# A change to a kernel

A Trainium2 kernel in Tile for eight cores. Each change is traced through the code before it is run; then its result is given, and at the end why.

## The inputs

From the reference program:

~~~python
D_MODEL = 1024
BATCH = 1
SEQ = 512
DEPTH = 1
HEAD_DIM = 64
FOX_HEADS = 8
SB_HEADS = 8
FOX_WIDTH = FOX_HEADS * HEAD_DIM
SB_WIDTH = SB_HEADS * HEAD_DIM
MIX_WIDTH = FOX_WIDTH + SB_WIDTH
IN_COLS = 3 * FOX_WIDTH + FOX_HEADS + 3 * SB_WIDTH
Q_BLOCK = 128
FORGET_BIAS_INIT = 3.0
N_EXPERTS = 32
TOP_K = 4
D_FF = D_MODEL
SWIGLU_LIMIT = 7.0
SWIGLU_ALPHA = 1.702
EXPERT_BLOCK = 128
NORM_EPS = 1e-5
kernel_name = "hybrid_fox_stickbreak_moe_layer"
_drawn_inputs = setup_float32
def setup_float32(seed: int = 0) -> dict:
    key = jax.random.key(0)
    ks = jax.random.split(key, 16)
    f32 = jnp.float32
    nrm = lambda k, shp, s: jax.random.normal(k, shp, f32) * s
    return {
        "x": nrm(ks[0], (BATCH, SEQ, D_MODEL), 1.0),
        "attn_norm_g": 1.0 + nrm(ks[1], (D_MODEL,), 0.02),
        "w_in": nrm(ks[2], (D_MODEL, IN_COLS), D_MODEL ** -0.5),
        "b_forget": FORGET_BIAS_INIT + nrm(ks[3], (FOX_HEADS,), 0.1),
        "fox_out_g": 1.0 + nrm(ks[4], (FOX_WIDTH,), 0.02),
        "sb_out_g": 1.0 + nrm(ks[5], (SB_WIDTH,), 0.02),
        "w_out": nrm(ks[6], (MIX_WIDTH, D_MODEL), MIX_WIDTH ** -0.5),
        "ffn_norm_g": 1.0 + nrm(ks[7], (D_MODEL,), 0.02),
        "w_router": nrm(ks[8], (D_MODEL, N_EXPERTS), D_MODEL ** -0.5),
        "b_router": nrm(ks[9], (N_EXPERTS,), 0.01),
        "w_gate_up": nrm(ks[10], (N_EXPERTS, D_MODEL, 2 * D_FF), D_MODEL ** -0.5),
        "b_gate_up": nrm(ks[11], (N_EXPERTS, 2 * D_FF), 0.01),
        "w_down": nrm(ks[12], (N_EXPERTS, D_FF, D_MODEL), D_FF ** -0.5),
        "b_down": nrm(ks[13], (N_EXPERTS, D_MODEL), 0.01),
        "final_norm_g": 1.0 + nrm(ks[14], (D_MODEL,), 0.02),
    }
def setup_float32(seed=0):
    import zlib
    import numpy as np
    out = dict(_drawn_inputs(seed))
    spreads = {}
    factors = {'b_gate_up': 8.0, 'b_down': 8.0, 'final_norm_g': 2.881}
    for name, (base, spread) in spreads.items():
        noise = np.random.default_rng([zlib.crc32(name.encode()), seed]).standard_normal(out[name].shape)
        drawn = base * np.exp(spread * noise) if base else spread * noise
        out[name] = __import__('jax').numpy.asarray(drawn.astype(out[name].dtype))
    for name, factor in factors.items():
        out[name] = (out[name] * factor).astype(out[name].dtype)
    return out
def setup_inputs():
    return {k: jnp.asarray(v).astype(jnp.bfloat16) for k, v in setup_float32(0).items()}
~~~

## The kernel

This version passes the check below. Lines that stand in the diff are not repeated here, as marked.

~~~python
# ... lines 1 to 6 stand in the diff
D = 1024
S = 512
KT = 8
C = 128
NE = 4
# ... lines 12 to 18 stand in the diff
    return {
        "b_forget": (CORES,),
        "w_gate_up": (CORES, None, None),
# ... lines 22 to 27 stand in the diff
    x = ins["x"]
    pid = nc.partition_id()
    def copy(eng, o, i):
        if eng == "a":
            nc.scalar.copy(o, i)
        else:
            nc.vector.tensor_copy(o, i)
    with (
        tc.sbuf_pool(name="pers", bufs=1) as pers,
        tc.sbuf_pool(name="ring", bufs=RING) as ring,
        tc.psum_pool(name="ps", bufs=2) as ps,
    ):
        def psum(tag, shape, dt=F32, name=None):
            return ps.tile(shape, dt, tag=tag, name=name or f"ps_{tag}")
        def const(name, n, base_val, fill, op, base, cm, step, dt=BF16):
            t = pers.tile([128, n], dt, name=name)
            nc.gpsimd.memset(t[:], base_val)
            nc.gpsimd.affine_select(
                out=t[:], in_=t[:], compare_op=op, fill=fill, base=base,
                pattern=[[step, n]], channel_multiplier=cm,
# ... lines 48 to 89 stand in the diff
        wr = pers.tile([128, KT, 32], BF16, name="wr")
        bd = pers.tile([32, D], BF16, name="bd")
# ... lines 92 to 308 stand in the diff
            h2T = at.tile([128, KT, 64], F32, name="h2T")
            nc.vector.tensor_copy(h2T[:], htp[:])
            lgp = psum("C", [64, 32], name="lgp")
            for kt in range(KT):
                nc.tensor.matmul(lgp[:], h2T[:, kt, :], wrf[:, kt, :], start=kt == 0, stop=kt == KT - 1)
            lg = at.tile([64, 32], F32, name="lg")
            nc.vector.tensor_tensor(lg[:], lgp[:], br[:], ALU.add)
            t8 = at.tile([64, 8], F32, name="t8")
# ... lines 317 to 322 stand in the diff
            mr = at.tile([64, 32], F32, name="mr")
# ... lines 324 to 331 stand in the diff
            nc.vector.reciprocal(gs[:], gs[:])
            nc.vector.tensor_scalar(gt[:], gt[:], gs[:], None, ALU.mult)
            nc.vector.tensor_copy(pay[:, D:D + 32], gt[:])
            nc.vector.tensor_tensor(pay[:, D + 32:D + 64], gt[:], pay[:, D:D + 32], ALU.subtract)
            with tc.collective(replica_groups=GROUPS, shared_outs=[h2all[:]], sems=1) as cc:
                (s0,) = cc.sems
                inc = cc.remote_dma_broadcast_einops(
                    h2all[:], pay[:], remote_sem=s0, repeat="R (i j) d -> S (R j) i d", sizes={"i": 4, "j": 16})
                cc.wait_inc(s0, inc, acquire=[h2all[:]])
            gtp = psum("C", [32, 64], BF16, name="gtp")
            nc.tensor.transpose(gtp[:], pay[:, D:D + 32], ident[0:64, 0:64])
            gT = at.tile([32, 64], BF16, name="gT")
            nc.vector.tensor_copy(gT[:], gtp[:])
            for hf in range(2):
# ... lines 346 to 351 stand in the diff
            ghl = mo.tile([128, 4, 2, NE], BF16, name="ghl")
            nc.vector.tensor_copy(
                ghl[:], h2all[:, :, D:D + 64].rearrange("p i (h e) -> p i h e", h=2)[:, :, :, bass.ds(pid * NE, NE)])
# ... lines 355 to 361 stand in the diff
            slot = mo.tile([128, 4, NE], F32, name="slot")
            nc.vector.scalar_tensor_tensor(slot[:], rk[:], 1.0, mk[:], ALU.add, ALU.mult)
            nc.vector.tensor_scalar(slot[:], slot[:], -1.0, None, ALU.add)
            recv = [mo.tile([128, 4, D], BF16, name=f"recv{k}") for k in range(2)]
            send = mo.tile([128, 4, D], BF16, name="send")
            ys = []
            pts = []
            def combine(es, k):
                with tc.collective(replica_groups=GROUPS, shared_outs=[recv[k][:]], sems=4) as cc:
                    for i in range(4):
                        for hf in range(2):
                            op = psum("D", [128, 512], name="sc")
                            for m, e in enumerate(es):
                                nc.tensor.matmul(op[:], pts[e][:, i * 128:(i + 1) * 128],
                                                 ys[e][:, hf * 512:(hf + 1) * 512],
                                                 start=m == 0, stop=m == len(es) - 1)
                            copy("v" if hf else "a", send[:, i, hf * 512:(hf + 1) * 512], op[:])
                    incs = []
                    for i in range(4):
                        incs.append(cc.remote_dma_broadcast_einops(
                            recv[k][:, i, :], send[:, i, :], remote_sem=cc.sems[i], rearrange="R (S j) d -> S (R j) d"))
                    for i in range(4):
                        cc.wait_inc(cc.sems[i], incs[i], acquire=[recv[k][:, i, :]])
# ... lines 385 to 391 stand in the diff
                    for d4 in range(4):
                        dt = hf * 4 + d4
                        for i in range(4):
                            nc.tensor.matmul(xp[:, d4, :], h2all[:, i, dt * 128:(dt + 1) * 128], oh[:, i, :],
                                             start=i == 0, stop=i == 3)
                    copy("v" if hf else "a", xT[:, hf * 4:hf * 4 + 4, :], xp[:])
                gsp = psum("D", [C, 2], name="gsp")
                for i in range(4):
                    nc.tensor.matmul(gsp[:], oh[:, i, :], ghl[:, i, :, e], start=i == 0, stop=i == 3)
                gsl = mo.tile([C, 1], F32, tag="gsl", bufs=2, name="gsl")
                nc.vector.tensor_reduce(gsl[:], gsp[:], AX.X, ALU.add)
                nc.vector.tensor_scalar(gsl[:], gsl[:], 1.0 / 1.702, None, ALU.mult)
                ptp = psum("D", [C, 4, 128], BF16, name="ptp2")
                for i in range(4):
                    nc.tensor.transpose(ptp[:, i, :], oh[:, i, :], ident[:])
                pt = mo.tile([C, S], BF16, name=f"pt{e}")
                copy("a", pt[:], ptp[:].rearrange("p a b -> p (a b)"))
                pts.append(pt)
                acts = mo.tile([128, 8, C], BF16, tag="acts", bufs=2, name="acts")
                for f in range(8):
                    wt = gu_t[e][f]
                    gp = psum("B", [128, 2, C], name="gp")
                    for gu in range(2):
                        for kt in range(KT):
                            nc.tensor.matmul(gp[:, gu, :], wt[:, kt, gu:256:2], xT[:, kt, :],
                                             start=kt == 0, stop=kt == KT - 1)
                    ix = e * 8 + f
                    gg = mo.tile([128, C], BF16, tag="gg", bufs=3, name="gg")
                    nc.vector.tensor_scalar(gg[:], gp[:, 0, :], bgT[:, ix:ix + 1], 7.0, ALU.add, ALU.min)
                    uu = mo.tile([128, C], BF16, tag="uu", bufs=3, name="uu")
                    nc.vector.tensor_scalar(uu[:], gp[:, 1, :], buT[:, ix:ix + 1], 8.0, ALU.add, ALU.min)
                    sg = mo.tile([128, C], BF16, tag="sg", bufs=3, name="sg")
                    nc.scalar.activation(sg[:], gg[:], ACT.Silu, scale=1.702)
                    nc.vector.scalar_tensor_tensor(acts[:, f, :], uu[:], -6.0, sg[:], ALU.max, ALU.mult)
                y = mo.tile([C, D], BF16, name=f"y{e}")
                yps = [psum("C", [C, 512], name="yp0"), psum("C", [C, 512], name="yp1")]
                for f in range(8):
                    for hf in range(2):
                        nc.tensor.matmul(yps[hf][:], acts[:, f, :],
                                         dn_t[e][f // 2][:, f % 2, hf * 512:(hf + 1) * 512],
                                         start=f == 0, stop=f == 7)
                nc.scalar.activation(y[:, 0:512], yps[0][:], ACT.Copy, scale=gsl[:])
                nc.vector.tensor_scalar(y[:, 512:1024], yps[1][:], gsl[:], None, ALU.mult)
                ys.append(y)
                if e == 2:
                    combine([0, 1, 2], 0)
                if e == 3:
                    combine([3], 1)
            acc = [psum("A", [64, 512], name="acc0"), psum("A", [64, 512], name="acc1")]
            n = 0
            for k in range(2):
                for i in range(4):
                    for hf in range(2):
                        nc.tensor.matmul(acc[hf][:], sel[:, i, :], recv[k][:, i, hf * 512:(hf + 1) * 512],
                                         start=n == 0, stop=n == 7)
                    n += 1
            for hf in range(2):
                nc.vector.tensor_tensor(x1[:, hf * 512:(hf + 1) * 512], acc[hf][:], x1[:, hf * 512:(hf + 1) * 512], ALU.add)
# ... lines 450 to 456 stand in the diff
            with tc.collective(replica_groups=GROUPS, shared_outs=[fin[:]], sems=1) as cc:
                (s0,) = cc.sems
                inc = cc.remote_dma_broadcast_einops(fin[:], res[:], remote_sem=s0, repeat="R p d -> S p R d")
                cc.wait_inc(s0, inc, acquire=[fin[:]])
            for i in range(4):
                nc.sync.dma_start(
                    out=out[0, i * 128:(i + 1) * 128, :].rearrange("(r j) d -> j r d", j=16),
                    in_=fin[i * 16:(i + 1) * 16, :, :])
~~~

## The check

Each version is built for the chip and then run in the instruction-level simulator with its race detector on. The run must end, and the outputs must be finite and agree with the reference within bounds. A version can fail by a data race, a semaphore race, a deadlock, NaN or inf, wrong values, a read of memory that it has not written, or a refusal by the build. The simulator fills memory that was never written with NaN and refuses most reads of bytes that still belong to an earlier tile. Tile gives a tile its slot at its first write; tiles of one tag take their slots in the order in which the code first writes them, while other ready work may be reordered; a deadlock over slots is found when the kernel is built. The race detector takes semaphore waits and drains, with what follows from them, as order. Queue order serves between TensorE's matmuls and transposes, except in the row-tile case below; on another engine it does not order a compute instruction's write after an earlier compute instruction's read, whatever the distance. It also counts as data races, when nothing orders them, two engines on one PSUM bank and 32-partition quadrant, reads included; two matmuls from different row tiles of one tiling mode into one bank and quadrant; and two Pool instructions in which different Q7 cores both read or both write the same 16 partitions, the cores being counted from each operand's start partition. A wait on an engine's compute instruction covers its earlier compute instructions. Most reads of SBUF or PSUM bytes last written under another tensor's name are refused, padding included.

## Change 1, to the kernel above

~~~diff
--- before.py
+++ after.py
@@ -1,6 +1,9 @@
+import ml_dtypes
+import numpy as np
 from concourse import bass, mybir
 F32 = mybir.dt.float32
 BF16 = mybir.dt.bfloat16
+F32R = mybir.dt.float32r
 ALU = mybir.AluOpType
 ACT = mybir.ActivationFunctionType
 AX = mybir.AxisListType
@@ -12,7 +15,9 @@
 EPS = 1e-5
 NEG = -1.0e30
 GROUPS = [list(range(8))]
-RING = 25
+RING = 23
+DEPTH = 3
+CT = 1410
 PAY = D + 64
 CORES = ("core_a", "core_b", "hbm")
 def input_shard_spec():
@@ -22,6 +27,22 @@
         "b_gate_up": (CORES, None),
         "w_down": (CORES, None, None),
     }
+def _const_table():
+    t = np.zeros((128, CT), np.float32)
+    p = np.arange(128)[:, None]
+    f = np.arange(128)[None, :]
+    t[:, 0:128] = np.where(f > p, NEG, 0.0)
+    t[:, 128:256] = np.where(p >= f, NEG, 0.0)
+    t[:, 256:384] = p < f
+    t[:, 384:512] = f
+    for i in range(4):
+        for j in range(16):
+            t[j::16, 512 + i * 64 + i * 16 + j] = 1.0
+    t[0:64, 768] = 1.0
+    t[64:128, 769] = 1.0
+    t[:, 770:1282] = p <= np.arange(512)[None, :]
+    t[:, 1282:1410] = -1.0 * (p >= f)
+    return t.astype(ml_dtypes.bfloat16)
 def kernel(tc, ins, outs):
     nc = tc.nc
     out = outs[0]
@@ -48,42 +69,21 @@
             )
             return t
         mhalf = pers.tile([128, 4], F32, name="mhalf")
+        def rsqrt(o, i, n, eps):
+            p, f = i.shape[0], i.shape[1]
+            nc.vector.tensor_scalar(o, i, 1.0 / n, eps, ALU.mult, ALU.add)
+            nc.gpsimd.tensor_tensor(o, o, mhalf[0:p, 0:f], ALU.pow)
+        vec = pers.tile([32, 128], BF16, name="vec")
+        nc.vector.memset(vec[:], 0.0)
+        ident = const("ident", 128, 0.0, 1.0, ALU.not_equal, 0, 1, -1)
         nc.gpsimd.memset(mhalf[:], -0.5)
-        def rsqrt(o, i, eps):
-            p, n = i.shape[0], i.shape[1]
-            nc.vector.tensor_scalar(o, i, eps, None, ALU.add)
-            nc.gpsimd.tensor_tensor(o, o, mhalf[0:p, 0:n], ALU.pow)
-        ident = const("ident", 128, 0.0, 1.0, ALU.not_equal, 0, 1, -1)
-        nident = const("nident", 128, 0.0, -1.0, ALU.not_equal, 0, 1, -1)
-        identf = const("identf", 128, 0.0, 1.0, ALU.not_equal, 0, 1, -1, F32)
-        mfox = const("mfox", 128, 0.0, NEG, ALU.is_ge, 0, 1, -1)
-        msb = const("msb", 128, 0.0, NEG, ALU.is_gt, 0, -1, 1)
-        m01 = const("m01", 128, 1.0, 0.0, ALU.is_gt, 0, -1, 1)
-        uext = const("uext", 512, 1.0, 0.0, ALU.is_ge, 0, -1, 1)
-        nl = const("nl", 128, -1.0, 0.0, ALU.is_ge, 0, 1, -1)
-        ust = const("ust", 128, 1.0, 0.0, ALU.is_gt, 0, -1, 1)
-        nones = pers.tile([128, 128], BF16, name="nones")
-        nc.gpsimd.memset(nones[:], -1.0)
-        ones = pers.tile([128, 128], BF16, name="ones")
-        nc.gpsimd.memset(ones[:], 1.0)
-        ind = pers.tile([128, 2], BF16, name="ind")
-        nc.gpsimd.memset(ind[:], 0.0)
-        nc.gpsimd.memset(ind[0:64, 0:1], 1.0)
-        nc.gpsimd.memset(ind[64:128, 1:2], 1.0)
-        iota = pers.tile([128, C], F32, name="iota")
-        nc.gpsimd.iota(iota[:], [[1, C]], base=0, channel_multiplier=0,
-                       allow_small_or_imprecise_dtypes=True)
-        sel = pers.tile([128, 4, 64], BF16, name="sel")
-        nc.gpsimd.memset(sel[:], 0.0)
-        for i in range(4):
-            for r in range(8):
-                nc.gpsimd.affine_select(
-                    out=sel[:, i, i * 16:(i + 1) * 16], in_=sel[:, i, i * 16:(i + 1) * 16],
-                    compare_op=ALU.not_equal, fill=1.0, base=-16 * r,
-                    pattern=[[-1, 16]], channel_multiplier=1,
-                )
-        vec = pers.tile([32, 128], BF16, name="vec")
-        nc.gpsimd.memset(vec[:], 0.0)
+        ctab = nc.inline_tensor(_const_table(), name="ctab")
+        ct = pers.tile([128, CT], BF16, name="ct")
+        mfox, msb = ct[:, 0:128], ct[:, 128:256]
+        ust, iotab = ct[:, 256:384], ct[:, 384:512]
+        sel = ct[:, 512:768].rearrange("p (i m) -> p i m", i=4)
+        ind = ct[:, 768:770]
+        xt = [None] * 4
         bgu = pers.tile([32, 256], BF16, name="bgu")
         bft = pers.tile([128, 1], BF16, name="bft")
         xo = pers.tile([64, D], BF16, name="xo")
@@ -92,217 +92,255 @@
         br = pers.tile([64, 32], BF16, name="br")
         g2b = pers.tile([64, D], BF16, name="g2b")
         gfb = pers.tile([64, D], BF16, name="gfb")
+        vecT = pers.tile([128, 32], F32, name="vecT")
+        bgT = pers.tile([128, 32], F32, name="bgT")
+        buT = pers.tile([128, 32], F32, name="buT")
+        ones = pers.tile([128, 128], BF16, name="ones")
+        identf = pers.tile([128, 128], F32, name="identf")
+        identr = pers.tile([128, 128], F32R, name="identr")
+        uext = pers.tile([128, 512], F32R, name="uext")
+        nl = pers.tile([128, 128], F32R, name="nl")
+        nones = pers.tile([128, 128], F32R, name="nones")
         h2all = pers.tile([128, 4, PAY], BF16, name="h2all")
-        y_send = pers.tile([128, 4, 128], BF16, name="y_send")
-        y_recv = pers.tile([16, 8, 4, 128], BF16, name="y_recv")
         pay = pers.tile([64, PAY], BF16, name="pay")
         x1 = pers.tile([64, D], F32, name="x1")
-        with tc.sbuf_pool(name="attn", bufs=1) as at:
-            w = at.tile([128, KT, 386], BF16, name="w")
+        wgu = ins["w_gate_up"]
+        wdn = ins["w_down"]
+        gu_t = [[None] * 8 for _ in range(NE)]
+        dn_t = [[None] * 4 for _ in range(NE)]
+        flight = []
+        def bulk(t_out, src):
+            d = nc.sync.dma_start(out=t_out, in_=src)
+            if len(flight) >= DEPTH:
+                tc.add_manual_dep(
+                    d.ins, flight[-DEPTH].ins.name,
+                    mybir.DependencyInfo(mybir.DependencyClass.Sync, mybir.DependencyReason.DATA),
+                    reason="bulk depth")
+            flight.append(d)
+        def chunk(e, c):
+            if c < 8:
+                t = ring.tile([128, 8, 256], BF16, tag="w", name=f"gu{e}_{c}")
+                bulk(t[:], wgu[e].rearrange("(kt p) c -> p kt c", p=128)[:, :, c * 256:(c + 1) * 256])
+                gu_t[e][c] = t
+            else:
+                f = c - 8
+                t = ring.tile([128, 2, D], BF16, tag="w", name=f"dn{e}_{f}")
+                bulk(t[:], wdn[e, f * 256:(f + 1) * 256, :].rearrange("(k p) c -> p k c", p=128))
+                dn_t[e][f] = t
+        def stream(e):
+            for c in range(12):
+                chunk(e, c)
+        a0 = tc.alloc_tile_pool(name="a0", bufs=1)
+        qT = a0.tile([128, S], F32R, name="qT")
+        kT = a0.tile([128, S], F32R, name="kT")
+        v = a0.tile([128, 4, 128], F32R, name="v")
+        spf = a0.tile([128, 4], F32R, name="spf")
+        rs4 = a0.tile([128, 4], F32, name="rs4")
+        nrs4 = a0.tile([128, 4], F32, name="nrs4")
+        rs4r = a0.tile([128, 4], F32R, name="rs4r")
+        rsb = a0.tile([128, S], F32, name="rsb")
+        nbf = a0.tile([128, 1], F32, name="nbf")
+        y_send = a0.tile([128, 4, 128], F32, name="y_send")
+        wo = []
+        with tc.sbuf_pool(name="a1", bufs=1) as at:
+            w = at.tile([128, KT, 386], BF16, name="wqkv")
+            wf = at.tile([128, KT, 386], F32R, name="wf")
             win = ins["w_in"]
             wv = win.rearrange("(kt p) c -> p kt c", p=128)
-            offs = [0, 1544, 512, 2056, 1024, 2568]
-            xt = []
             for i in range(4):
                 t = at.tile([128, D], BF16, name=f"xt{i}")
                 nc.sync.dma_start(out=t[:], in_=x[0, i * 128:(i + 1) * 128, :])
-                xt.append(t)
+                xt[i] = t
             nc.scalar.dma_start(out=vec[0:8, :], in_=ins["attn_norm_g"].rearrange("(a b) -> a b", b=128))
-            nc.scalar.dma_start(out=vec[8:16, 0:64], in_=ins["fox_out_g"].rearrange("(a b) -> a b", b=64))
-            nc.scalar.dma_start(out=vec[8:16, 64:128], in_=ins["sb_out_g"].rearrange("(a b) -> a b", b=64))
-            for n, o in enumerate(offs):
-                nc.sync.dma_start(out=w[:, :, n * 64:(n + 1) * 64], in_=wv[:, :, bass.ds(pid * 64 + o, 64)])
+            for n, o in enumerate([0, 1544, 512, 2056, 1024, 2568]):
+                (nc.scalar if n < 3 else nc.sync).dma_start(
+                    out=w[:, :, n * 64:(n + 1) * 64], in_=wv[:, :, bass.ds(pid * 64 + o, 64)])
             nc.sync.dma_start(out=w[:, :, 384:385], in_=wv[:, :, bass.ds(pid + 1536, 1)], allow_slow_non_contiguous=True)
-            nc.scalar.dma_start(out=bgu[:], in_=ins["b_gate_up"].rearrange("e (f c) -> (e f) c", c=256))
-            nc.scalar.dma_start(out=bft[:], in_=ins["b_forget"][None, :].to_broadcast([128, 1]))
-            for i in range(4):
-                nc.scalar.dma_start(out=xo[i * 16:(i + 1) * 16, :], in_=x[0, bass.ds(pid * 16 + i * 128, 16), :])
-            wgu = ins["w_gate_up"]
-            wdn = ins["w_down"]
-            gu_t = [[None] * 8 for _ in range(NE)]
-            dn_t = [[None] * 4 for _ in range(NE)]
-            def stream(e):
-                for f in range(8):
-                    t = ring.tile([128, 8, 256], BF16, tag="w", name=f"gu{e}_{f}")
-                    nc.sync.dma_start(
-                        out=t[:],
-                        in_=wgu[e].rearrange("(kt p) c -> p kt c", p=128)[:, :, f * 256:(f + 1) * 256],
-                    )
-                    gu_t[e][f] = t
-                for f in range(4):
-                    t = ring.tile([128, 2, D], BF16, tag="w", name=f"dn{e}_{f}")
-                    nc.sync.dma_start(
-                        out=t[:],
-                        in_=wdn[e, f * 256:(f + 1) * 256, :].rearrange("(k p) c -> p k c", p=128),
-                    )
-                    dn_t[e][f] = t
-            wo = []
+            nc.vector.memset(w[:, :, 385:386], 0.0)
+            nc.sync.dma_start(out=ct[:], in_=ctab[:, 0:CT])
+            nc.sync.dma_start(out=bft[:], in_=ins["b_forget"][None, :].to_broadcast([128, 1]))
+            nc.sync.dma_start(out=vec[8:16, 0:64], in_=ins["fox_out_g"].rearrange("(a b) -> a b", b=64))
+            nc.sync.dma_start(out=vec[8:16, 64:128], in_=ins["sb_out_g"].rearrange("(a b) -> a b", b=64))
             for c in range(4):
                 t = ring.tile([128, 2, D], BF16, tag="w", name=f"wo{c}")
                 for b in range(2):
-                    nc.sync.dma_start(out=t[b * 64:(b + 1) * 64], in_=ins["w_out"][b * 512 + c * 128:b * 512 + (c + 1) * 128].rearrange("(r p) d -> p r d", p=64))
+                    bulk(t[b * 64:(b + 1) * 64], ins["w_out"][b * 512 + c * 128:b * 512 + (c + 1) * 128].rearrange("(r p) d -> p r d", p=64))
                 wo.append(t)
-            nc.scalar.dma_start(out=wr[:], in_=ins["w_router"].rearrange("(kt p) e -> p kt e", p=128))
-            nc.scalar.dma_start(out=bd[:], in_=ins["b_down"][:, :])
-            nc.scalar.dma_start(out=br[:], in_=ins["b_router"][None, :].to_broadcast([64, 32]))
-            nc.scalar.dma_start(out=g2b[:], in_=ins["ffn_norm_g"][None, :].to_broadcast([64, D]))
-            nc.scalar.dma_start(out=gfb[:], in_=ins["final_norm_g"][None, :].to_broadcast([64, D]))
-            stream(0)
+            for i in range(4):
+                nc.sync.dma_start(out=xo[i * 16:(i + 1) * 16, :], in_=x[0, bass.ds(pid * 16 + i * 128, 16), :])
+            chunk(0, 0)
+            nc.sync.dma_start(out=wr[:], in_=ins["w_router"].rearrange("(kt p) e -> p kt e", p=128))
+            nc.sync.dma_start(out=br[:], in_=ins["b_router"][None, :].to_broadcast([64, 32]))
+            chunk(0, 1)
+            nc.sync.dma_start(out=bgu[:], in_=ins["b_gate_up"].rearrange("e (f c) -> (e f) c", c=256))
+            nc.sync.dma_start(out=bd[:], in_=ins["b_down"][:, :])
+            chunk(0, 2)
+            nc.sync.dma_start(out=g2b[:], in_=ins["ffn_norm_g"][None, :].to_broadcast([64, D]))
+            nc.sync.dma_start(out=gfb[:], in_=ins["final_norm_g"][None, :].to_broadcast([64, D]))
+            for c in range(3, 12):
+                chunk(0, c)
             stream(1)
-            for gb_ in (g2b, gfb):
-                nc.gpsimd.tensor_scalar(gb_[:], gb_[:], 32.0, None, ALU.mult)
-            vp = psum("A", [128, 32], BF16)
-            nc.tensor.transpose(vp[:], vec[:], ident[0:32, 0:32])
-            vecT = pers.tile([128, 32], F32, name="vecT")
-            nc.vector.tensor_copy(vecT[:, 0:8], vp[:, 0:8])
-            nc.vector.tensor_scalar(vecT[:, 8:16], vp[:, 8:16], float(512 ** 0.5), None, ALU.mult)
-            bgp = psum("A", [128, 2, 32], BF16)
-            nc.tensor.transpose(bgp[:, 0, :], bgu[:, 0:256:2], ident[0:32, 0:32])
-            nc.tensor.transpose(bgp[:, 1, :], bgu[:, 1:256:2], ident[0:32, 0:32])
-            bgT = pers.tile([128, 32], F32, name="bgT")
-            buT = pers.tile([128, 32], F32, name="buT")
-            nc.vector.tensor_copy(bgT[:], bgp[:, 0, :])
-            nc.vector.tensor_scalar(buT[:], bgp[:, 1, :], 1.0, None, ALU.add)
-            nbf = pers.tile([128, 1], F32, name="nbf")
-            nc.vector.tensor_scalar(nbf[:], bft[:], -1.0, None, ALU.mult)
-            hT = at.tile([128, KT, S], BF16, name="hT")
+            vp = psum("A", [128, 8], BF16)
+            nc.tensor.transpose(vp[:], vec[0:8, :], ident[0:8, 0:8])
+            nc.vector.tensor_copy(vecT[:, 0:8], vp[:])
+            xT = at.tile([128, KT, S], F32R, name="xT")
             junk = at.tile([128, D], BF16, name="junk")
-            for kt in range(KT):
-                nc.vector.tensor_scalar(w[:, kt, 0:385], w[:, kt, 0:385], vecT[:, kt:kt + 1], None, ALU.mult)
             for i in range(4):
                 ss = at.tile([128, 1], F32, name=f"ss{i}")
                 nc.scalar.activation(junk[:], xt[i][:], ACT.Square, accum_out=ss[:])
-                rs = at.tile([128, 1], F32, name=f"rs{i}")
-                rsqrt(rs[:], ss[:], D * EPS)
-                nc.vector.tensor_scalar(xt[i][:], xt[i][:], rs[:], 32.0, ALU.mult, ALU.mult)
+                rsqrt(rs4[:, i:i + 1], ss[:], D, EPS)
                 tp = psum("A", [128, KT, 128], BF16)
                 for kt in range(KT):
                     nc.tensor.transpose(tp[:, kt, :], xt[i][:, kt * 128:(kt + 1) * 128], ident[:])
-                copy("v" if i % 2 else "a", hT[:, :, i * 128:(i + 1) * 128], tp[:])
-            qT = at.tile([128, S], BF16, name="qT")
-            kT = at.tile([128, S], BF16, name="kT")
+                nc.vector.tensor_copy(xT[:, :, i * 128:(i + 1) * 128], tp[:])
+            for kt in range(KT):
+                if kt % 2:
+                    nc.scalar.activation(wf[:, kt, :], w[:, kt, :], ACT.Copy, scale=vecT[:, kt:kt + 1])
+                else:
+                    nc.gpsimd.tensor_scalar(wf[:, kt, :], w[:, kt, :], vecT[:, kt:kt + 1], None, ALU.mult)
+            nc.gpsimd.tensor_copy(identr[:], ident[:])
+            nc.gpsimd.tensor_copy(identf[:], ident[:])
+            nc.gpsimd.memset(ones[:], 1.0)
+            nc.gpsimd.tensor_copy(uext[:], ct[:, 770:1282])
+            nc.gpsimd.tensor_copy(nl[:], ct[:, 1282:1410])
+            nc.gpsimd.tensor_scalar(nones[:], ones[:], -1.0, None, ALU.mult)
+            nc.vector.tensor_scalar(nbf[:], bft[:], -1.0, None, ALU.mult)
+            nc.vector.tensor_copy(rs4r[:], rs4[:])
+            nc.vector.tensor_scalar(nrs4[:], rs4[:], -1.0, None, ALU.mult)
             qp = psum("B", [128, S])
             for kt in range(KT):
-                nc.tensor.matmul(qp[:], w[:, kt, 0:128], hT[:, kt, :], start=kt == 0, stop=kt == KT - 1)
-            nc.scalar.activation(qT[:], qp[:], ACT.Copy, scale=0.125)
+                nc.tensor.matmul(qp[:], wf[:, kt, 0:128], xT[:, kt, :], start=kt == 0, stop=kt == KT - 1)
+            rsp = psum("A", [128, S])
+            for i in range(4):
+                nc.tensor.matmul(rsp[:, i * 128:(i + 1) * 128], rs4r[:, i:i + 1].to_broadcast([128, 128]), identr[:],
+                                 start=True, stop=True)
+            nc.scalar.copy(rsb[:], rsp[:])
+            nc.vector.scalar_tensor_tensor(qT[:], qp[:], 0.125, rsb[:], ALU.mult, ALU.mult)
             kp = psum("B", [128, S])
             for kt in range(KT):
-                nc.tensor.matmul(kp[:], w[:, kt, 128:256], hT[:, kt, :], start=kt == 0, stop=kt == KT - 1)
-            nc.vector.tensor_copy(kT[:], kp[:])
-            v = at.tile([128, 4, 128], BF16, name="v")
-            spf = at.tile([128, 4], F32, name="spf")
-            for i in range(4):
-                vps = psum("C", [128, 129])
+                nc.tensor.matmul(kp[:], wf[:, kt, 128:256], xT[:, kt, :], start=kt == 0, stop=kt == KT - 1)
+            nc.vector.tensor_tensor(kT[:], kp[:], rsb[:], ALU.mult)
+            for i in range(4):
+                vps = psum("C", [128, 130])
                 for kt in range(KT):
-                    nc.tensor.matmul(vps[:], hT[:, kt, i * 128:(i + 1) * 128], w[:, kt, 256:385],
+                    nc.tensor.matmul(vps[:], xT[:, kt, i * 128:(i + 1) * 128], wf[:, kt, 256:386],
                                      start=kt == 0, stop=kt == KT - 1)
-                nc.vector.tensor_copy(v[:, i, :], vps[:, 0:128])
-                nc.scalar.activation(spf[:, i:i + 1], vps[:, 128:129], ACT.Softplus, bias=nbf[:], scale=-1.0)
-            spl = at.tile([128, 2, 4], BF16, name="spl")
-            nc.vector.tensor_copy(spl[:, 0, :], spf[:])
-            nc.vector.tensor_tensor(spl[:, 1, :], spf[:], spl[:, 0, :], ALU.subtract)
-            cps = psum("A", [128, S])
-            n = 0
-            for i in range(4):
-                for hl in range(2):
-                    nc.tensor.matmul(cps[:, i * 128:], spl[:, hl, i:i + 1].to_broadcast([128, 128]),
-                                     uext[:, 0:S - i * 128], start=n == 0, stop=n == 7)
-                    n += 1
-            cb = at.tile([128, S], F32, name="cb")
-            nc.scalar.copy(cb[:], cps[:])
+                nc.scalar.activation(spf[:, i:i + 1], vps[:, 128:129], ACT.Softplus, bias=nbf[:], scale=nrs4[:, i:i + 1])
+                nc.vector.tensor_scalar(v[:, i, :], vps[:, 0:128], rs4[:, i:i + 1], None, ALU.mult)
+        a2 = tc.alloc_tile_pool(name="a2", bufs=1, reuse_waits="tile")
+        y_recv = a2.tile([16, 8, 4, 128], F32, name="y_recv")
+        wof = a2.tile([128, 8, D], F32R, name="wof")
+        yn = a2.tile([128, 8, 128], F32R, name="yn")
+        for r in range(8):
+            nc.gpsimd.tensor_copy(wof[:, r, :], wo[r // 2][:, r % 2, :])
+        nc.gpsimd.memset(yn[:].bitcast(F32), 0.0)
+        with tc.sbuf_pool(name="a3", bufs=1, reuse_waits="tile") as at:
             zps = []
             sps = []
             for kb in range(4):
                 z = psum("B" if kb < 2 else "C", [128, S - kb * 128], name=f"z{kb}")
                 nc.tensor.matmul(z[:], kT[64:128, kb * 128:(kb + 1) * 128], qT[64:128, kb * 128:],
-                                 start=True, stop=True)
-                sp = at.tile([128, S - kb * 128], F32, name=f"sp{kb}")
+                                 start=True, stop=False)
+                nc.tensor.matmul(z[:, 0:128], ident[:], msb, start=False, stop=True)
+                sp = at.tile([128, S - kb * 128], F32R, name=f"sp{kb}")
                 nc.scalar.activation(sp[:], z[:], ACT.Softplus)
-                hi = at.tile([128, S - kb * 128], BF16, name=f"hi{kb}")
-                lo = at.tile([128, S - kb * 128], BF16, name=f"lo{kb}")
-                nc.vector.tensor_tensor(sp[:, 0:128], sp[:, 0:128], m01[:], ALU.mult)
-                nc.vector.tensor_copy(hi[:], sp[:])
-                nc.vector.tensor_tensor(lo[:], sp[:], hi[:], ALU.subtract)
                 zps.append(z)
-                sps.append((hi, lo))
-            aT = []
-            for kb in range(4):
-                z = zps[kb]
-                for k2 in range(kb, 4):
-                    o = (k2 - kb) * 128
-                    nc.tensor.matmul(z[:, o:], nl[:] if k2 == kb else nones[:], sps[k2][0][:],
-                                     start=False, stop=True, skip_group_check=True)
-                nc.tensor.matmul(z[:], nident[:], sps[kb][1][:], start=False, stop=True, skip_group_check=True)
-                nc.tensor.matmul(z[:, 0:128], ident[:], msb[:], start=False, stop=True, skip_group_check=True)
-                a = at.tile([128, S - kb * 128], BF16, name=f"aT{kb}")
-                nc.scalar.activation(a[:], z[:], ACT.Exp)
-                aT.append(a)
-            for i in range(4):
+                sps.append(sp)
+            cps = psum("A", [128, S])
+            for i in range(4):
+                nc.tensor.matmul(cps[:, i * 128:], spf[:, i:i + 1].to_broadcast([128, 128]),
+                                 uext[:, 0:S - i * 128], start=i == 0, stop=i == 3)
+            cb = at.tile([128, S], F32, name="cb")
+            nc.vector.tensor_copy(cb[:], cps[:])
+            aT = [None] * 4
+            def fox(i):
                 n = (i + 1) * 128
                 sp_ = psum("D", [128, S], name="sfox")
                 nc.tensor.matmul(sp_[:, 0:n], qT[0:64, i * 128:n], kT[0:64, 0:n], start=True, stop=False)
-                nc.tensor.matmul(sp_[:, i * 128:n], ident[:], mfox[:], start=False, stop=True)
+                nc.tensor.matmul(sp_[:, i * 128:n], ident[:], mfox, start=False, stop=True)
                 L = at.tile([128, S], F32, tag="L", bufs=2, name="L")
                 mx = at.tile([128, 1], F32, tag="mx", bufs=2, name="mx")
                 nc.vector.tensor_tensor(L[:, 0:n], sp_[:, 0:n], cb[:, 0:n], ALU.add)
                 nc.vector.tensor_reduce(mx[:], L[:, 0:n], AX.X, ALU.max, negate=True)
-                P = at.tile([128, S], BF16, tag="P", bufs=2, name="P")
+                P = at.tile([128, S], F32, tag="P", bufs=2, name="P")
                 den = at.tile([128, 1], F32, tag="den", bufs=2, name="den")
                 nc.scalar.activation(P[:, 0:n], L[:, 0:n], ACT.Exp, bias=mx[:], accum_out=den[:])
                 rd = at.tile([128, 1], F32, tag="rd", bufs=2, name="rd")
                 nc.vector.reciprocal(rd[:], den[:])
-                ptp = psum("A", [128, 4, 128], BF16, name="ptp")
+                ptp = psum("A", [128, 4, 128], F32, name="ptp")
                 for kb in range(i + 1):
-                    nc.tensor.transpose(ptp[:, kb, :], P[:, kb * 128:(kb + 1) * 128], ident[:])
-                PT = at.tile([128, 4, 128], BF16, tag="PT", bufs=2, name="PT")
+                    nc.tensor.transpose(ptp[:, kb, :], P[:, kb * 128:(kb + 1) * 128], identf[:])
+                PT = at.tile([128, 4, 128], F32R, tag="PT", bufs=2, name="PT")
                 nc.vector.tensor_copy(PT[:, 0:i + 1, :], ptp[:, 0:i + 1, :])
                 yp = psum("A", [128, 64], name="yfox")
                 for kb in range(i + 1):
                     nc.tensor.matmul(yp[:], PT[:, kb, :], v[:, kb, 0:64], start=kb == 0, stop=kb == i)
                 nc.vector.tensor_scalar(y_send[:, i, 0:64], yp[:], rd[:], None, ALU.mult)
+            def suffix(kb):
+                z = zps[kb]
+                for k2 in range(kb, 4):
+                    o = (k2 - kb) * 128
+                    nc.tensor.matmul(z[:, o:], nl[:] if k2 == kb else nones[:], sps[k2][:],
+                                     start=False, stop=True, skip_group_check=True)
+                a = at.tile([128, S - kb * 128], F32R, name=f"aT{kb}")
+                nc.scalar.activation(a[:], z[:], ACT.Exp)
+                aT[kb] = a
+            def sby(i):
                 ysb = psum("D", [128, 64], name="ysb")
                 for kb in range(i + 1):
                     o = (i - kb) * 128
                     nc.tensor.matmul(ysb[:], aT[kb][:, o:o + 128], v[:, kb, 64:128], start=kb == 0, stop=kb == i)
                 nc.vector.tensor_copy(y_send[:, i, 64:128], ysb[:])
+            for i in range(4):
+                fox(i)
+                suffix(i)
+                sby(i)
             with tc.collective(replica_groups=GROUPS, shared_outs=[y_recv[:]], sems=1) as cc:
                 (s0,) = cc.sems
                 inc = cc.remote_dma_broadcast_einops(
                     y_recv[:], y_send[:], remote_sem=s0, rearrange="R (S j) i d -> S j R i d")
                 cc.wait_inc(s0, inc, acquire=[y_recv[:]])
-            ytp = psum("A", [128, 8, 64], BF16, name="ytp")
+        with tc.sbuf_pool(name="a4", bufs=1, reuse_waits="tile") as at:
+            vp2 = psum("C", [128, 16], BF16, name="vp2")
+            nc.tensor.transpose(vp2[:], vec[0:16, :], ident[0:16, 0:16])
+            nc.vector.tensor_copy(vecT[:, 8:16], vp2[:, 8:16])
+            bgp = psum("C", [128, 2, 32], BF16, name="bgp")
+            nc.tensor.transpose(bgp[:, 0, :], bgu[:, 0:256:2], ident[0:32, 0:32])
+            nc.tensor.transpose(bgp[:, 1, :], bgu[:, 1:256:2], ident[0:32, 0:32])
+            nc.vector.tensor_copy(bgT[:], bgp[:, 0, :])
+            nc.vector.tensor_scalar(buT[:], bgp[:, 1, :], 1.0, None, ALU.add)
+            wrf = at.tile([128, KT, 32], F32, name="wrf")
+            nc.gpsimd.tensor_copy(wrf[:], wr[:])
+            ytp = psum("A", [128, 8, 64], F32, name="ytp")
             for r in range(8):
                 for i in range(4):
-                    nc.tensor.transpose(ytp[:, r, i * 16:(i + 1) * 16], y_recv[:, r, i, :], ident[0:16, 0:16])
+                    nc.tensor.transpose(ytp[:, r, i * 16:(i + 1) * 16], y_recv[:, r, i, :], identf[0:16, 0:16])
             ysq = at.tile([128, 8, 64], BF16, name="ysq")
             nc.scalar.activation(ysq[:], ytp[:], ACT.Square)
             yg = at.tile([128, 8, 64], F32, name="yg")
             nc.vector.tensor_tensor(yg[:], ytp[:], vecT[:, 8:16].unsqueeze(2).to_broadcast([128, 8, 64]), ALU.mult)
             ssp = psum("A", [64, 2], name="ssp")
             for r in range(8):
-                nc.tensor.matmul(ssp[:], ysq[:, r, :], ind[:], start=r == 0, stop=r == 7)
+                nc.tensor.matmul(ssp[:], ysq[:, r, :], ind, start=r == 0, stop=r == 7)
             rsy = at.tile([64, 2], F32, name="rsy")
-            rsqrt(rsy[:], ssp[:], 512 * EPS)
-            rse = at.tile([64, 2, 64], F32, name="rse")
+            rsqrt(rsy[:], ssp[:], 512, EPS)
+            rse = at.tile([64, 2, 64], F32R, name="rse")
             nc.vector.tensor_copy(rse[:], rsy[:].unsqueeze(2).to_broadcast([64, 2, 64]))
-            rsb = psum("A", [128, 64], name="rsb")
-            nc.tensor.matmul(rsb[:], rse[:].rearrange("p a b -> p (a b)"), identf[0:64, 0:64], start=True, stop=True)
-            yn = at.tile([128, 8, 64], BF16, name="yn")
-            nc.vector.tensor_tensor(yn[:], yg[:], rsb[:].unsqueeze(1).to_broadcast([128, 8, 64]), ALU.mult)
+            rsb2 = psum("A", [128, 64], name="rsb2")
+            nc.tensor.matmul(rsb2[:], rse[:].rearrange("p a b -> p (a b)"), identr[0:64, 0:64], start=True, stop=True)
+            nc.vector.tensor_tensor(yn[:, :, 0:64], yg[:], rsb2[:].unsqueeze(1).to_broadcast([128, 8, 64]), ALU.mult)
             for hf in range(2):
-                op = psum("B", [64, 512], name="op")
+                op = psum("B", [128, 512], name="op")
                 for r in range(8):
-                    nc.tensor.matmul(op[:], yn[:, r, :], wo[r // 2][:, r % 2, hf * 512:(hf + 1) * 512], start=r == 0, stop=r == 7)
-                nc.vector.tensor_tensor(x1[:, hf * 512:(hf + 1) * 512], op[:], xo[:, hf * 512:(hf + 1) * 512], ALU.add)
+                    nc.tensor.matmul(op[:], yn[:, r, :], wof[:, r, hf * 512:(hf + 1) * 512], start=r == 0, stop=r == 7)
+                nc.vector.tensor_tensor(x1[:, hf * 512:(hf + 1) * 512], op[0:64, :], xo[:, hf * 512:(hf + 1) * 512], ALU.add)
             j2 = at.tile([64, D], BF16, name="j2")
             ss2 = at.tile([64, 1], F32, name="ss2")
             nc.scalar.activation(j2[:], x1[:], ACT.Square, accum_out=ss2[:])
-            rsqrt(ss2[:], ss2[:], D * EPS)
+            rsqrt(ss2[:], ss2[:], D, EPS)
             h2f = at.tile([64, D], F32, name="h2f")
             nc.vector.scalar_tensor_tensor(h2f[:], x1[:], ss2[:], g2b[:], ALU.mult, ALU.mult)
             nc.scalar.copy(pay[:, 0:D], h2f[:])
-            wrf = at.tile([128, KT, 32], F32, name="wrf")
-            nc.vector.tensor_copy(wrf[:], wr[:])
             htp = psum("C", [128, KT, 64], name="htp")
             for kt in range(KT):
                 nc.tensor.transpose(htp[:, kt, :], h2f[:, kt * 128:(kt + 1) * 128], identf[0:64, 0:64])
@@ -317,6 +355,8 @@
             nc.vector.max(t8[:], lg[:])
             nmx = at.tile([64, 1], F32, name="nmx")
             nc.vector.tensor_scalar(nmx[:], t8[:, 0:1], -1.0, None, ALU.mult)
+            ex = at.tile([64, 32], F32, name="ex")
+            nc.scalar.activation(ex[:], lg[:], ACT.Exp, bias=nmx[:])
             v8 = at.tile([64, 8], F32, name="v8")
             nc.vector.memset(v8[:], -3.0e38)
             nc.vector.tensor_copy(v8[:, 0:4], t8[:, 0:4])
@@ -324,8 +364,6 @@
             nc.vector.match_replace(mr[:], v8[:], lg[:], -2.0e38)
             msk = at.tile([64, 32], F32, name="msk")
             nc.vector.tensor_tensor(msk[:], mr[:], lg[:], ALU.not_equal)
-            ex = at.tile([64, 32], F32, name="ex")
-            nc.scalar.activation(ex[:], lg[:], ACT.Exp, bias=nmx[:])
             gt = at.tile([64, 32], F32, name="gt")
             gs = at.tile([64, 1], F32, name="gs")
             nc.vector.scalar_tensor_tensor(gt[:], ex[:], 1.0, msk[:], ALU.mult, ALU.mult, accum_out=gs[:])
@@ -346,6 +384,8 @@
                 op = psum("B", [64, 512], name="op")
                 nc.tensor.matmul(op[:], gT[:], bd[:, hf * 512:(hf + 1) * 512], start=True, stop=True)
                 nc.vector.tensor_tensor(x1[:, hf * 512:(hf + 1) * 512], op[:], x1[:, hf * 512:(hf + 1) * 512], ALU.add)
+        a2.release()
+        a0.release()
         stream(2)
         stream(3)
         with tc.sbuf_pool(name="moe", bufs=1, reuse_waits="tile") as mo:
@@ -355,7 +395,7 @@
             mk = mo.tile([128, 4, NE], BF16, name="mk")
             nc.vector.tensor_scalar(mk[:], ghl[:, :, 0, :], 0.0, None, ALU.is_gt)
             rk = psum("A", [128, 4, NE], name="rk")
-            nc.tensor.matmul(rk[:], ust[:], mk[:], start=True, stop=False)
+            nc.tensor.matmul(rk[:], ust, mk[:], start=True, stop=False)
             for i in range(3):
                 nc.tensor.matmul(rk[:, i + 1:, :], ones[:], mk[:, i:i + 1, :].to_broadcast([128, 3 - i, NE]),
                                  start=False, stop=i == 2)
@@ -385,7 +425,7 @@
             for e in range(NE):
                 oh = mo.tile([128, 4, C], BF16, tag="oh", bufs=2, name="oh")
                 for i in range(4):
-                    nc.vector.tensor_scalar(oh[:, i, :], iota[:], slot[:, i, e:e + 1], None, ALU.is_equal)
+                    nc.vector.tensor_scalar(oh[:, i, :], iotab, slot[:, i, e:e + 1], None, ALU.is_equal)
                 xT = mo.tile([128, KT, C], BF16, tag="xT", bufs=2, name="xT")
                 for hf in range(2):
                     xp = psum("A", [128, 4, C], name="xp")
@@ -450,7 +490,7 @@
             j3 = mo.tile([64, D], BF16, name="j3")
             ss3 = mo.tile([64, 1], F32, name="ss3")
             nc.scalar.activation(j3[:], x1[:], ACT.Square, accum_out=ss3[:])
-            rsqrt(ss3[:], ss3[:], D * EPS)
+            rsqrt(ss3[:], ss3[:], D, EPS)
             res = mo.tile([64, D], BF16, name="res")
             nc.vector.scalar_tensor_tensor(res[:], x1[:], ss3[:], gfb[:], ALU.mult, ALU.mult)
             fin = mo.tile([64, 8, D], BF16, name="fin")
~~~

### Trace

1. The diff in order.
   - Header: `RING = 23` (was 25), `DEPTH`, `CT = 1410`, `_const_table`, F32R.
   - Constants: gpsimd-built masks give way to slices of `ct`; `rsqrt` takes the mean.
   - `pers`: F32R copies `identr`, `uext`, `nl`, `nones`; `y_send` and `y_recv` leave it.
   - `bulk` adds depth dependencies to ring DMAs.
   - Pools `a0` (long-lived), `a1` (projection), `a2` (`y_recv`, `wof`, `yn`), `a3` (attention) and `a4` (router) replace `attn`.
   - Projection and attention run in F32R, and the norm scale moves after the matmul.
   - Expert part: `ust`, `iotab`, `rsqrt` arguments, pool releases.

2. Table contents. `msb` kept 0 where f-p > 0, and the table sets NEG where p >= f. `mfox` is NEG where f > p on both sides. `ust` is p < f; `uext` is p <= f; `nl` is -1 where p >= f. For `sel`, i=0, j=0 sets rows 0, 16, … 112 at column 512, and i=3, j=15 sets rows 15, 31, … 127 at 512+192+48+15 = 767. The last region ends at 1282+128 = 1410 = `CT`. Indices up to 127 are exact in bf16. The table agrees with the removed code.

3. Is the norm rescaled consistently? `rsqrt` gives (ss/n + eps)^-0.5, so the old factors 32 and sqrt(512) are contained in it, and their multiplications are gone from `g2b`, `gfb` and `vecT[:, 8:16]`. Query and key columns get `rsb`: `rs4r[:, i:i+1].to_broadcast` against `identr` yields rs[n] in every row. `v` takes `rs4`, and the forget gate takes `scale=nrs4` with `bias=nbf`, giving -(rs·u) - b. Values agree.

4. Are bytes read before they are written? `wf[:, kt, :]` reads 386 columns: 384 from six DMAs, column 384 from one, and column 385 from `nc.vector.memset(w[:, :, 385:386], 0.0)`. `vec` is zeroed whole before its DMAs. The upper half of `yn` is filled through `yn[:].bitcast(F32)`, the same tile. `vecT[:, 8:16]` is written in `a4` before `yg`. Nothing is left unwritten.

5. Attention by hand. `z0` is 512 columns and one bank, and `msb` joins before Softplus, so masked entries give 0 and later Exp gives 0. In `suffix(0)`, k2=3 writes `z[:, 384:]` with 128 columns from `sps[3]`; `suffix(3)` writes 128. `z0`, `z1` hold both B slots and `z2`, `z3` both C slots; `fox` uses D and A only. The Trainium skill's PSUM page says a matmul without `first_mm` adds where the bit is set; no other start touches those banks, so the sum continues. `ptp` in F32 is 4·128·4 = 2048 bytes, exactly one bank; `ytp` is 8·64·4 = 2048 as well.

6. Row tiles: `kT[64:128]` followed by full-height `ident` into `z` uses a 64-row and a 128-row matmul, which are not two row tiles of one tiling mode. The `fox` scores go to tag D, another bank. No conflict appears.

7. Ring slots. `wo` takes 4 and two experts take 24, 28 tiles against 23 slots. The four `wo` tiles free after the `wof` copies, so 27 can be written; `dn1_3` waits for `gu0_0`, freed by the first expert's matmuls. Does anything before that sit on sync behind `dn1_3`? No printed ordinary sync DMA follows `stream(1)` until `stream(2)`. The depth dependencies point only backwards. No cycle shows.

8. Engine legality: the new gpsimd instructions read `w`, `wo`, `ct`, `ident`, `wr`, all SBUF. Both operands of each new F32R matmul are F32R. No PSUM reaches Pool.

9. SBUF bytes per partition, slots rounded up to 32. `pers`: `mhalf` 32, `vec` 256, `ident` 256, `ct` 2848, `bgu` 512, `bft` 32, `xo` 2048, `wr` 512, `bd` 2048, `br` 64, `g2b` and `gfb` 4096, `vecT`, `bgT`, `buT` 384, `ones` 256, `identf` and `identr` 1024, `uext` 2048, `nl` and `nones` 1024, `h2all` 8704, `pay` 2176, `x1` 4096. That is 32416. The ring is 23·4096 = 94208, bringing 126624.

10. `a0`: `qT`, `kT`, `v`, `rsb`, `y_send` at 2048 each are 10240, plus five small tiles at 32, so 10400; running 137024. `a1` adds `w` 6176, `wf` 12352, `xt` 8192, `xT` 16384, `junk` 2048 and `ss` 128, 45280 in all: 182304, which fits.

11. `a2` stays open under `a3`. `y_recv` is 8·4·128·4 = 16384 (its 16 partitions do not shrink the cost), `wof` 8·1024·4 = 32768, `yn` 4096: 53248, running 190272. `a3`: `sp` 2048+1536+1024+512 = 5120, `aT` 5120, `cb` 2048, `L`, `P`, `PT` twice 2048 each = 12288, and `mx`, `den`, `rd` 192: 24768. The peak is 215040.

12. The Trainium skill's SBUF page leaves 224 - 16 = about 208 KiB, or 212992 bytes. The peak exceeds it by 2048. Does the old kernel contradict that limit? Its `pers` is about 39104, ring 102400, and the printed `moe` tiles about 70200, near 211700, just below. One more ring slot there would have exceeded it, so the limit and the passing version agree.

13. Could `a3` overlap something? `a0` and `a2` are released only after `a4`, `wof` and `y_recv` are read after `a3`, and the ring is open throughout. `reuse_waits="tile"` concerns waits on reused space, and only `a1`'s space is available for reuse, already counted.

14. Weighing: the arithmetic, masks, slots and banks close. The space sum under `a3` does not, on every schedule, and it would be met while building. The remaining doubt is the exact usable size and padding. The forecast is a build refusal for lack of SBUF space.

Verdict before the run: the build refuses it (chance of passing: 21 in 100).

### Result

The version was refused by the build.

~~~text
ValueError: Not enough space for pool "a3" with 24.1875 kb per partition, max_allocated=0 in MemoryType.SB. There was 22.03125 kb per partition left
Pool allocated at kernel.py:265
~~~

## Trying a fix

Steps 11, 12 and 14 found this fault. Pool `a3` asks 24.1875 kb, 24768 bytes, and 22.03125 kb, 22560 bytes, is left: 2208 short. A repair can free that below `a3`; one 4096-byte slot of `RING = 23` suffices, leaving every buffer pair intact.

~~~diff
--- before.py
+++ after.py
@@ -16,5 +16,5 @@
 NEG = -1.0e30
 GROUPS = [list(range(8))]
-RING = 23
+RING = 22
 DEPTH = 3
 CT = 1410
~~~

One slot fewer gives `a3` 26656 bytes for its 24768, with 1888 to spare; `a4` and `moe` gain too. After the four `wo` tiles free, 26 of the 28 tiles can be written, so `dn1_2` and `dn1_3` both wait for expert 0, where only `dn1_3` did. That needs no new kind of wait. The risk is mainly a second fault in the F32R instructions, the constant table or the depth dependencies, none of which the refused build confirmed. Chance of passing: 70 in 100.

The patched version passed the check.

The run confirms that one slot less makes room for `a3`, and that the later pools and the 22-slot ring pass the check; the patched version was not run on a chip. The patch cures the fault for the check and adds no order beyond its slot waits. It gives up some prefetch: `dn1_2` now also waits for a slot that expert 0 frees. No other printed place needs mending.

## Why change 1 failed

The rule is capacity: all pools open together must fit in a partition, which the Trainium skill's SBUF page puts at about 208 KiB usable, and the build enforces it. Before the change, 25 slots fitted because `y_send` and `y_recv` were BF16, and no `wof` or widened `yn` stood open beside F32R attention tiles.

On a chip. The build refuses this version, so no program exists and nothing reaches a chip.

The trace in hindsight. The forecast of a refusal was right. Steps 9 to 12 decided it, and their pool sums recount.

One figure holds only against the page's limit. Step 12's "The peak exceeds it by 2048" is right for 212992 bytes, but the space actually left was 160 bytes less than that limit implies. The printed lines do not account for those bytes.

The comparison with the old kernel in step 12 holds: the `moe` tiles, all in the kernel or the diff, sum to 70144, and the total is 211648. Step 8's list of what the new gpsimd instructions read leaves out `ones` and `vecT`, which are in SBUF too.

The result settles step 14's doubt about the usable size. The patched version differs only in `RING`, so it also bears out, for this check, the closures of steps 2 to 8 on values, unwritten bytes, row tiles and legality; the ring argument of step 7 was run there with 22 slots, not 23.

To carry over. When a change widens tiles or keeps pools open across phases, add up in bytes, at each pool's start, that pool and every pool still open, including a tile of few partitions at its full per-partition size, and compare the sum with about 208 KiB.
